# A change to a kernel

A Trainium2 kernel in raw Bass. Each change is traced through the code before it is run; then its result is given, and at the end why.

## The inputs

From the reference program:

~~~python
D_MODEL = 1024
BATCH = 1
SEQ = 512
DEPTH = 2
CHUNK = 64
Q_BLOCK = 128
MEM_LEN = 256
MLA_HEADS = 8
QK_NOPE_DIM = 64
QK_ROPE_DIM = 32
V_HEAD_DIM = 64
Q_LORA_RANK = 256
KV_LORA_RANK = 256
MLA_WIDTH = MLA_HEADS * V_HEAD_DIM
CONV_WIDTH = D_MODEL - MLA_WIDTH
CONV_TAPS = 31
IN_COLS = Q_LORA_RANK + KV_LORA_RANK + QK_ROPE_DIM + 2 * CONV_WIDTH
XA_HEADS = 4
XA_HEAD_DIM = D_MODEL // XA_HEADS
FFN_HIDDEN = ((8 * D_MODEL + 3 * 256 - 1) // (3 * 256)) * 256
ALPHA = (2.0 * DEPTH) ** 0.25
BETA = (8.0 * DEPTH) ** -0.25
ROPE_BASE = 10000.0
LN_EPS = 1e-5
RMS_EPS = 1e-6
DEPTH_2 = 1
HEAD_DIM = 64
ATTN_PAIRS = ((128, 1), (512, 4), (2048, 16))
ATTN_GROUPS = 3
ATTN_HEADS_PER_GROUP = 8
ATTN_BLOCK = 64
ROPE_THETA = 10000.0
RET_HEADS = 8
RET_QK_DIM = 64
RET_V_DIM = 128
RET_CHUNK = 128
MOE_GROUPS = 8
MOE_EXPERTS_PER_GROUP = 8
MOE_N_EXPERTS = MOE_GROUPS * MOE_EXPERTS_PER_GROUP
MOE_TOP_K = 2
MOE_HIDDEN = 512
MOE_BLOCK = 128
NORM_EPS = 1e-6
def setup_inputs(seed=0):
    out = dict(first_inputs(seed))
    for name, value in second_inputs(seed + 1).items():
        if name != "x":
            out[name + "_2"] = value
    return out
def setup_inputs(seed=0):
    import zlib
    import numpy as np
    out = dict(_drawn_inputs(seed))
    spreads = {}
    factors = {'mix_b_in': 4.368,
     'mla_q_norm': 8.0,
     'mla_kv_norm': 8.0,
     'conv_dw_b': 3.391,
     'conv_norm_g': 4.239,
     'conv_norm_b': 5.552,
     'norm_mix_w_2': 2.918,
     'b_branch_gate_2': 8.0,
     'ret_gn_w_2': 5.31,
     'norm_moe_w_2': 2.952,
     'moe_b_group_2': 6.906,
     'moe_b_expert_2': 7.187,
     'norm_final_w_2': 2.786}
    for name, (base, spread) in spreads.items():
        noise = np.random.default_rng([zlib.crc32(name.encode()), seed]).standard_normal(out[name].shape)
        drawn = base * np.exp(spread * noise) if base else spread * noise
        out[name] = jnp.asarray(drawn.astype(out[name].dtype))
    for name, factor in factors.items():
        out[name] = (out[name] * factor).astype(out[name].dtype)
    return out
~~~

## The kernel

This version passes the check below. Parts that the changes do not touch are left out, as marked.

~~~python
from contextlib import ExitStack, nullcontext
import numpy as np
import concourse.bass as bass
from concourse import mybir
F32 = mybir.dt.float32
F32R = mybir.dt.float32r
I32 = mybir.dt.int32
BF16 = mybir.dt.bfloat16
F16 = mybir.dt.float16
ALU = mybir.AluOpType
ACT = mybir.ActivationFunctionType
AX = mybir.AxisListType
P = 128
S = 512
NT = S // P
D = 1024
KD = D // P
# ... lines 18 to 21 left out
HEADS, NOPE, ROPE, VDIM = 8, 64, 32, 64
# ... lines 23 to 26 left out
TAPS = 31
# ... lines 28 to 37 left out
DIL = 4
WINDOWS = ((128, 1), (512, 4), (2048, 16))
RH, RQK, RV = 8, 64, 128
GROUPS, PER_GROUP = 8, 8
EXPERTS = GROUPS * PER_GROUP
# ... lines 43 to 49 left out
FAR = 1024.0
VCOLS = NG * P
PC_LAYER = 1 + 2 * CT + 4 + CT * TAPS + 3 * CT
PC_KR, PC_UA, PC_UG, PC_QN, PC_W = 0, 1, 1 + CT, 1 + 2 * CT, 5 + 2 * CT
# ... lines 54 to 65 left out
    def then_inc(self, semaphore, by):
        return self
class Lane:
# ... lines 69 to 73 left out
    def wait_ge(self, semaphore, value):
        if value and self.seen.get(semaphore, 0) < value:
            self.seen[semaphore] = value
            if self.engine is not None:
                self.engine.wait_ge(self.net.handles[semaphore], value)
    def tick(self, *mark):
        semaphore = f"{self.stage}_{self.name}_done"
        self.count += 1
        self.latest = (semaphore, self.count)
        self.net.note(mark, self.latest)
        return self.net.handles.get(semaphore), 1
    def lands(self, semaphore, *mark):
        self.net.landed[semaphore] = self.net.landed.get(semaphore, 0) + 16
        self.net.note(mark, (semaphore, self.net.landed[semaphore]))
        return self.net.handles.get(semaphore), 16
# ... lines 89 to 92 left out
    def matmul(self, *a, **k):
        return self.engine.matmul(*a, **k) if self.engine is not None else Nothing()
    def transpose(self, *a, **k):
        return self.engine.transpose(*a, **k) if self.engine is not None else Nothing()
    def activation(self, *a, **k):
        return self.engine.activation(*a, **k) if self.engine is not None else Nothing()
# ... lines 99 to 102 left out
    def tensor_tensor(self, *a, **k):
        return self.engine.tensor_tensor(*a, **k) if self.engine is not None else Nothing()
    def scalar_tensor_tensor(self, *a, **k):
        return self.engine.scalar_tensor_tensor(*a, **k) if self.engine is not None else Nothing()
    def tensor_tensor_reduce(self, *a, **k):
        return self.engine.tensor_tensor_reduce(*a, **k) if self.engine is not None else Nothing()
    def tensor_tensor_scan(self, *a, **k):
        return self.engine.tensor_tensor_scan(*a, **k) if self.engine is not None else Nothing()
# ... lines 111 to 120 left out
    def dma_start(self, *a, **k):
        return self.engine.dma_start(*a, **k) if self.engine is not None else Nothing()
# ... lines 123 to 128 left out
class Banks:
    def __init__(self, net):
        self.net, self.free = net, [(n, None) for n in range(8)]
    def take(self, e, *product):
        n, mark = self.free.pop(0)
# ... lines 134 to 139 left out
class Net:
# ... lines 141 to 153 left out
    def at(self, *mark):
        return self.marks.get(mark, (None, 0)) if self.counting else self.marks[mark]
    def bank(self, *product):
        return self.psum[self.bank_of[product]] if product in self.bank_of or not self.counting else self.psum[0]
    def semaphores(self):
        for stage in STAGES:
            for lane in LANES:
                if any(v[0] == f"{stage}_{lane}_done" for v in self.marks.values()):
                    self.semaphore(f"{stage}_{lane}_done")
        for name in self.landed:
            self.semaphore(name)
    def semaphore(self, name):
# ... lines 166 to 169 left out
        at = (self.nc.sbuf_base + 31) // 32 * 32
# ... lines 171 to 174 left out
    def rounded(self, x):
        return bass.AP(self.twins[x.tensor.name], x.offset, x.ap)
    def carve_from(self, offset):
        self.taken = offset
    def carve(self, name, *free, parts=P, dt=F32, twin=False):
        n = int(np.prod(free))
        words = -(-(n if dt in (F32, I32) else (n + 1) // 2) // 8) * 8
        at = self.work_at + 4 * self.taken
        self.taken += words
        assert self.taken <= WORK, self.taken / 256
        t = self.nc.alloc_sbuf_tensor_at(name, [parts, n], dt, offset=at)
        if twin:
            self.twins[t.name] = self.nc.alloc_sbuf_tensor_at(f"{name}_rounded", [parts, n], F32R, offset=at)
        v = t[:, :]
        if len(free) == 2:
            v = v.rearrange("p (a b) -> p a b", a=free[0])
        if len(free) == 3:
            v = v.rearrange("p (a b c) -> p a b c", a=free[0], b=free[1])
        if len(free) == 4:
            v = v.rearrange("p (a b c d) -> p a b c d", a=free[0], b=free[1], c=free[2])
        return v
    def memory(self):
# ... lines 197 to 218 left out
        self.xT = self.sb_twin("xT", [P, KD, S])
# ... lines 220 to 223 left out
        carve, carve_from = self.carve, self.carve_from
# ... lines 225 to 298 left out
        self.ks = [carve(f"ks{j}", NG, S) for j in range(2)]
# ... lines 300 to 341 left out
        self.mT = carve("mT", KD, S, twin=True)
        carve_from(merge_tail)
        self.mT_low = carve("mT_low", KD, S, twin=True)
        self.merge_gates = [carve(f"merge_gates{j}", S) for j in range(4)]
        assert self.taken <= XT_LOW_AT
        W = GROUPS + EXPERTS
        carve_from(ret_at)
        self.hn_low, self.hn_high = carve("hn_low", NT, D, twin=True), carve("hn_high", NT, D, twin=True)
# ... lines 350 to 356 stand in the diff
        self.down8, self.iota64 = carve("down8", 8), carve("iota64", EXPERTS)
        self.logits = carve("logits", NT, W)
# ... lines 359 to 362 left out
        self.extra, self.ends = (carve(n, EXPERTS) for n in ("extra", "ends"))
        self.first_local = carve("first_local", NT, 2)
# ... lines 365 to 371 left out
        self.chosen = [carve(f"chosen{j}", NT, 2, CAP, twin=True) for j in range(2)]
# ... lines 373 to 380 left out
        self.rank, self.wide = (carve(n, NT, EXPERTS) for n in ("rank", "wide"))
# ... lines 382 to 388 stand in the diff
        self.xeT = [carve(f"xeT{j}", KD, 2, CAP) for j in range(2)]
# ... lines 390 to 449 left out
        for half in range(2):
# ... lines 451 to 453 left out
        for half in range(2):
# ... lines 455 to 461 left out
        for half in range(2):
# ... lines 463 to 495 left out
    def load_piece(self, e, n):
        name, slot, marks = self.slots[n]
        w = self.plan[n][1]
        for mark in marks:
            e.wait_ge(*self.at(*mark))
        if n == self.up_pieces[EXPERTS - 1]["moe_w3_2"][0]:
            rows = KD // 2
            to = self.expert_piece(n)
            e.dma_start(to[:, 0:rows, :], w[:, 0:rows, :]).then_inc(*e.lands("last_w3_half_landed", "last_half"))
            e.dma_start(to[:, rows:, :], w[:, rows:, :]).then_inc(*e.lands(f"piece_{name}_landed", "landed", n))
            return
        e.dma_start(self.piece_flat(n).rearrange("p (t n) -> p t n", t=w.shape[1]), w).then_inc(*e.lands(f"piece_{name}_landed", "landed", n))
    def load_first_reused(self, e, n):
        halves = []
        for piece in (n, n + 1):
            name, _, marks = self.slots[piece]
            to, w, rows = self.expert_piece(piece), self.plan[piece][1], self.piece_rows(piece) // 2
            halves.append((piece, f"piece_{name}_landed", marks, to, w, rows))
        e.wait_ge(*self.at("half_used", 0))
        for piece, landed, _, to, w, rows in halves:
            e.dma_start(to[:, 0:rows, :], w[:, 0:rows, :]).then_inc(*e.lands(landed, "half_landed", piece))
        for piece, landed, marks, to, w, rows in halves:
# ... lines 518 to 521 left out
        before = -1 if n == self.early else self.split_rank[n] - 3
# ... lines 523 to 564 left out
    def product(self, e, out, lhs, rhs, kt, first=True, last=True):
# ... lines 566 to 576 left out
    def transposes(self, e, bank, blocks, width=P, lo=0):
# ... lines 578 to 583 left out
        at = slice(half * S // 2, (half + 1) * S // 2)
        return lambda k: (self.xT[:, k, at], self.xT_low[:, k, at])
    def two_by_halves_pe(self, e, n, banks, key, marks):
        for half in range(2):
# ... lines 588 to 618 left out
    def rows_to_T_act(self, e, key, i, dst, parts=(0, 4)):
        for b in parts:
            src = self.bank(key, i, b)[:, :].rearrange("p (j c) -> p j c", j=4)
            e.wait_ge(*self.at(key, "turned", i, b))
            self.high_of(e, dst[:, b:b + 4, i * P:(i + 1) * P], src).then_inc(*e.tick(key, "high", i, b))
    def rows_to_T_dve(self, e, key, i, dst, low, parts=(0, 4)):
        for b in parts:
            src = self.bank(key, i, b)[:, :].rearrange("p (j c) -> p j c", j=4)
# ... lines 627 to 664 left out
    def out_tile_pe(self, e, key, kt, lhs, lhs_ready, half, k0, n, i):
        rows = self.piece_rows(n)
        last = k0 + rows == kt
        bank = self.psum[self.bank_of[key, half, i]] if k0 else self.banks.take(e, key, half, i)
# ... lines 669 to 671 left out
        self.product(e, bank[:, :], lambda k: lhs(k0 + k, i), self.piece_cols(n, 0, BANK), rows,
                     first=(k0 == 0), last=last).then_inc(*e.tick(key, "sum", half, i, k0))
# ... lines 674 to 678 left out
        for half in range(2):
# ... lines 680 to 709 left out
    def project_out_dve(self, e, key, label, kt, scale, normed, x_from, after=None, begun=0, late=0):
        pieces = 2 * len(range(0, kt, SLOT // BANK))
        first = max(pieces // 2, 3 if normed else 0)
# ... lines 713 to 755 left out
        for name, dst, src in (("pos", self.pos_i, a["positions"][0].partition_broadcast(P)),
                               ("freq", self.freq, a["c_freq"]), ("cols", self.cols[:, :], a["cols"]),
                               ("swap_q", self.swap_q[:, :], a["c_swap_q"]), ("mask_q", self.mask_q, a["c_mask_q"])):
# ... lines 759 to 818 left out
        bank = self.banks.take(e, "q_turn", layer, g)
# ... lines 820 to 827 left out
        bank = self.banks.take(e, "q_swap", layer, g)
# ... lines 829 to 833 left out
        bank = self.banks.take(e, "q", layer, h // 2)
# ... lines 835 to 837 left out
        bank = self.banks.take(e, "k", layer, h // 2)
# ... lines 839 to 852 left out
    def head_act(self, e, layer, h):
        rows = slice(h % 2 * NOPE, (h % 2 + 1) * NOPE)
# ... lines 855 to 865 left out
    def head_dve(self, e, layer, h):
        rows = slice(h % 4 * ROPE, (h % 4 + 1) * ROPE)
# ... lines 868 to 883 left out
        l, banks, at = layer, self.banks, self.at
# ... lines 885 to 929 left out
        bank = banks.take(e, "kr_swap", l)
# ... lines 931 to 1005 left out
        bank = self.banks.take(e, "zT", layer, i)
# ... lines 1007 to 1028 left out
    def half_values_pe(self, e, layer, u):
# ... lines 1030 to 1039 left out
        self.product(e, self.bank("mem_v", layer, q, m)[:, 0:2 * P],
                     lambda k: self.memT[:, k0 + k, m * P:(m + 1) * P], lambda k: cols(k0 + k), KD // 2,
                     first=(k0 == 0), last=(k0 > 0)).then_inc(*e.tick("pe", "mem_v", layer, q, m, k0))
# ... lines 1043 to 1068 left out
        l, at = layer, self.at
# ... lines 1070 to 1155 left out
        l, at = layer, self.at
# ... lines 1157 to 1238 left out
        bank = self.bank("zT", layer, i)
# ... lines 1240 to 1279 left out
        l, banks, at = layer, self.banks, self.at
# ... lines 1281 to 1359 left out
        l, at, a = layer, self.at, self.a
# ... lines 1361 to 1404 left out
        l, at = layer, self.at
# ... lines 1406 to 1497 left out
        for half in range(2):
# ... lines 1499 to 1552 left out
        l, at, a = layer, self.at, self.a
# ... lines 1554 to 1587 left out
        l, at = layer, self.at
# ... lines 1589 to 1631 left out
        for mark in ready:
# ... lines 1633 to 1657 left out
        bank = self.bank("a_qk", pair, n)
# ... lines 1659 to 1675 left out
        half, part, label = n // 4, n % 2, "retention gate"
# ... lines 1677 to 1689 left out
    def item_pe(self, e, pair, item):
# ... lines 1691 to 1710 left out
        bank, x = self.banks.take(e, "a_v", pair, n), self.x_tile(n)
        for part, piece in enumerate(self.held):
            rows = self.piece_rows(piece)
            e.wait_ge(*self.piece_ready(piece))
            ins = self.product(e, bank[:, 0:VCOLS], lambda k: x(part * rows + k), self.piece_cols(piece, 0, VCOLS), rows,
                               first=(part == 0), last=(part == 1))
# ... lines 1717 to 1724 left out
        half, label = n // 4, "retention gate"
# ... lines 1726 to 1785 left out
    def attention_pe(self, e):
# ... lines 1787 to 1790 left out
        for n in range(len(steps) + 1):
            first, second, others = self.items_beside(n)
# ... lines 1793 to 1826 left out
        bank = self.banks.take(e, "apT", n, 2)
# ... lines 1828 to 1832 left out
        bank = self.banks.take(e, "ay", pair) if r == 0 else self.bank("ay", pair)
# ... lines 1834 to 1847 left out
    def attention_act(self, e):
        e.begin("attention")
        a, at = self.a, self.at
# ... lines 1851 to 1857 left out
        for n in range(len(steps) + 1):
            first, second, others = self.items_beside(n)
# ... lines 1860 to 1880 left out
        at = 4 * ((2 * n + hh) % 4)
# ... lines 1882 to 1894 left out
    def attention_dve(self, e):
# ... lines 1896 to 1899 left out
        for n in range(len(steps)):
            first, second, others = self.items_beside(n)
# ... lines 1902 to 1941 left out
        for half in range(2):
# ... lines 1943 to 1958 left out
        bank = self.banks.take(e, "rs", h, j)
# ... lines 1960 to 1967 left out
        banks, at = self.banks, self.at
# ... lines 1969 to 1998 left out
        bank = self.banks.take(e, label, c4)
# ... lines 2000 to 2010 left out
        for name, dst, src in (("ahead", self.ahead, a["c_ahead"]), ("behind", self.behind, a["c_behind"]),
                               ("cos", self.cos_r, a["c_cos_a"]),
                               ("sin", self.sin_r, a["c_sin_a"]),
                               ("decays", self.root[:, 0:2, :], a["decays"].partition_broadcast(P))):
            e.dma_start(dst, src).then_inc(*e.lands("side_loads", "r_tables", name))
        self.load_norm(e, "ret_norm", a["ret_gn_w_2"][0], None, "ffn1b", "normed", NT - 1)
    def retention_act(self, e):
        e.begin("retention")
        at = self.at
# ... lines 2020 to 2036 left out
        for half in range(2):
# ... lines 2038 to 2046 left out
        for half in range(2):
# ... lines 2048 to 2056 left out
        for h in range(RH):
# ... lines 2058 to 2060 left out
            for i in range(NT):
                dst = self.head_rows(i, h)
# ... lines 2063 to 2103 left out
        at = (NT - 1 - j) * P
# ... lines 2105 to 2110 left out
    def retention_dve(self, e):
        e.begin("retention")
        at = self.at
# ... lines 2114 to 2153 left out
        for half in range(2):
            rows = self.y_ret[half]
# ... lines 2156 to 2167 left out
        for h in range(RH):
# ... lines 2169 to 2186 left out
            for i in range(NT):
                dst = self.head_rows(i, h)
# ... lines 2189 to 2194 left out
    def retention_pool(self, e):
        e.begin("retention")
        e.dma_start(self.slot_table.rearrange("(b c) o -> b (c o)", c=CAP),
                    self.a["c_no_row"].rearrange("(b c) o -> b (c o)", c=CAP)).then_inc(*e.lands("no_rows", "no_rows"))
# ... lines 2199 to 2214 left out
    def merge_pe(self, e):
        e.begin("merge")
        banks, at = self.banks, self.at
        y_of = {"attention": (lambda k: (self.y_attT[:, k, :], self.y_attT_low[k]), NT, [("ay_split", pair) for pair in range(4)]),
                "retention": (lambda k: (self.y_retT[:, k, :], self.y_retT_low[:, k, :]), KD, self.x_marks("y_retT"))}
        for c0, branch in self.merge_groups():
# ... lines 2221 to 2233 left out
            for c in (c0, c0 + 1):
                bank = banks.take(e, "m_branch", branch, c)
                e.wait_ge(*self.piece_ready(n))
                for mark in ready:
                    e.wait_ge(*at(*mark))
# ... lines 2239 to 2252 left out
        at = self.at
# ... lines 2254 to 2277 left out
        at = self.at
# ... lines 2279 to 2303 left out
        self.project_out_dve(e, "merge_out", "mixer out", KD, 1.0, False, lambda i: ("ffn1b", "normed", i), normed)
# ... lines 2305 to 2335 stand in the diff
            ins = e.transpose(bank[:, 0:P], self.ident[:, :], self.ident[:, :])
        ins.then_inc(*e.tick("pe", key))
        self.banks.give((key,), "pe", key)
# ... lines 2339 to 2345 stand in the diff
    def rows_to_T_pe_f32(self, e, i):
        for b in (0, 4):
            bank = self.banks.take(e, "hnT", i, b)
            e.wait_ge(*self.at("moe_norm", "rms", i))
            self.transposes(e, bank, [self.hn_low[:, i, (b + j) * P:(b + j + 1) * P] for j in range(4)]).then_inc(
                *e.tick("pe", "hnT", i, b))
            self.banks.give(("hnT", i, b), "hnT", i, b)
    def router_act(self, e):
        e.begin("router")
        a, at = self.a, self.at
        e.wait_ge(*at("m_sum", KD - 1))
        for name, dst, src in (("tri", self.tri, a["c_tri"]),
                               ("w", self.router_w, a["router_w"].rearrange("(p t) n -> p t n", p=P)),
                               ("b", self.router_b, a["router_b"].partition_broadcast(P)),
                               ("down", self.down8, a["c_down8"].partition_broadcast(P)),
                               ("assign", self.assign, a["c_assign"]),
                               ("iota", self.iota64, a["c_iota64"].partition_broadcast(P))):
# ... lines 2363 to 2368 stand in the diff
        self.hn_turned_act(e, NT - 1)
# ... lines 2370 to 2372 left out
    def hn_split_dve(self, e, i):
        e.wait_ge(*self.at("pe", "hnT", i, 4))
        e.wait_ge(*self.at("hn_high", i))
        self.low_of(e, self.hn_low[:, i, :], self.hn_low[:, i, :], self.hn_high[:, i, :]).then_inc(*e.tick("hn_split", i))
    def hn_turned_act(self, e, i):
        for b in (0, 4):
            e.wait_ge(*self.at("pe", "hnT", i, b))
            e.activation(self.xT[:, b:b + 4, i * P:(i + 1) * P],
                         self.bank("hnT", i, b)[:, :].rearrange("p (j c) -> p j c", j=4), ACT.Copy).then_inc(
                *e.tick("hnT", i, b))
    def router_pool(self, e):
# ... lines 2384 to 2386 left out
        e.memset(self.ones, 1.0).then_inc(*e.tick("ones"))
        for i in range(NT):
            self.root_pool(e, i, 1, "moe_norm", i)
    def first_best(self, e, out, scores, best):
# ... lines 2391 to 2395 left out
        e.tensor_tensor(self.t8, scores, best.unsqueeze(2).broadcast_to([P, NT, 8]), ALU.is_equal).then_inc(*e.tick())
# ... lines 2397 to 2401 left out
        e.tensor_tensor(out, down, top.unsqueeze(2).broadcast_to([P, NT, 8]), ALU.is_equal).then_inc(*e.tick())
    def row(self, x, n):
        return x.unsqueeze(1).broadcast_to([P, NT, n])
    def router_dve(self, e):
        e.begin("router")
        at = self.at
        W = GROUPS + EXPERTS
        logits, oh_g, ohs, wide = self.logits, self.oh_g, self.ohs, self.wide
        gmax, m1, m2 = self.v4[0], self.v4[3], self.v4[4]
        e.wait_ge(*at("router_tables", "iota"))
        e.tensor_copy(self.spread_room(self.slot_order), self.spread(self.iota64)).then_inc(*e.tick())
        e.wait_ge(*e.own())
        e.tensor_scalar(self.from_far, self.slot_order, -1.0, FAR, ALU.mult, ALU.add).then_inc(*e.tick())
        for i in range(1, NT):
            self.hn_split_dve(e, i)
        e.wait_ge(*at("pe", "router"))
        e.tensor_tensor(logits, self.bank("router")[:, 0:NT * W].rearrange("p (i w) -> p i w", i=NT),
                        self.row(self.router_b, W), ALU.add).then_inc(*e.tick("logits"))
        self.first_best(e, oh_g, logits[:, :, 0:GROUPS], gmax)
        e.wait_ge(*e.own())
        e.tensor_tensor(wide.rearrange("p i (e g) -> p i e g", e=PER_GROUP),
                        logits[:, :, GROUPS:].rearrange("p i (g e) -> p i e g", g=GROUPS),
                        oh_g.unsqueeze(2).broadcast_to([P, NT, PER_GROUP, GROUPS]), ALU.mult).then_inc(*e.tick())
# ... lines 2425 to 2431 left out
        self.first_best(e, ohs[1], s8, m2)
# ... lines 2433 to 2439 stand in the diff
        ranks = self.bank("rank")[:, 0:NT * EXPERTS].rearrange("p (i e) -> p i e", i=NT)
        e.scalar_tensor_tensor(out=self.first_local, in0=self.both[:, :, 0:2], scalar=FAR, in1=ranks[:, :, 0:2],
                               op0=ALU.mult, op1=ALU.subtract).then_inc(*e.tick("first_local"))
        e.wait_ge(*e.own())
        self.chosen_dve(e, 0, self.first_local)
        e.scalar_tensor_tensor(out=self.local.rearrange("p i e -> p (i e)"), in0=self.both.rearrange("p i e -> p (i e)"),
                               scalar=FAR, in1=self.bank("rank")[:, 0:NT * EXPERTS], op0=ALU.mult,
                               op1=ALU.subtract).then_inc(*e.tick("local"))
    def spread(self, slots):
        return slots.rearrange("p (a d b) -> p d b a", a=4, d=2)
    def spread_room(self, columns):
        return columns.rearrange("p (d b a) -> p d b a", d=2, b=8)
    def ranked_dve(self, e):
        rank, gmax, m1, m2, d_ = self.rank, self.v4[0], self.v4[3], self.v4[4], self.v4[5]
        e.tensor_tensor(self.g8, self.logits[:, :, 0:GROUPS], gmax.unsqueeze(2).broadcast_to([P, NT, 8]),
                        ALU.subtract).then_inc(*e.tick("g8"))
        e.tensor_tensor(d_, m2, m1, ALU.subtract).then_inc(*e.tick("apart"))
        e.tensor_copy(rank.rearrange("p i e -> p (i e)"), self.bank("rank")[:, 0:NT * EXPERTS]).then_inc(
            *e.tick("rank_copied"))
    def counts_dve(self, e):
        at = self.at
        ends, extra = self.ends, self.extra
        count = self.bank("count")[:, 0:EXPERTS]
        e.wait_ge(*at("pe", "count"))
        e.tensor_scalar(extra, count, float(CAP), None, ALU.is_gt).then_inc(*e.tick())
        for m in range(2, S // CAP):
            e.wait_ge(*e.own())
# ... lines 2467 to 2473 stand in the diff
        e.wait_ge(*e.own())
        e.tensor_tensor(self.e15, ends.unsqueeze(1).broadcast_to([P, MORE, EXPERTS]),
                        self.iota64[:, 0:MORE].unsqueeze(2).broadcast_to([P, MORE, EXPERTS]), ALU.is_le).then_inc(*e.tick())
        e.wait_ge(*e.own())
        e.tensor_reduce(self.more_f[:, 0:MORE], self.e15, AX.X, ALU.add).then_inc(*e.tick())
        e.wait_ge(*e.own())
        e.tensor_scalar(self.more_f[:, 0:MORE], self.more_f[:, 0:MORE], float(EXPERTS - 1), None, ALU.min).then_inc(*e.tick())
        e.wait_ge(*e.own())
        e.tensor_copy(self.more_f[:, MORE:MORE + 1], ends[:, EXPERTS - 1:EXPERTS]).then_inc(*e.tick())
        e.wait_ge(*e.own())
        e.tensor_copy(self.more_i, self.more_f).then_inc(*e.tick("more"))
    def gates_dve(self, e):
        at = self.at
# ... lines 2487 to 2504 left out
    def picks_dve(self, e, n):
        pick = self.picks[n]
        e.wait_ge(*e.own())
        e.tensor_tensor(pick.rearrange("p i (g e) -> p i g e", g=GROUPS),
                        self.oh_g.unsqueeze(3).broadcast_to([P, NT, GROUPS, PER_GROUP]),
                        self.ohs[n].unsqueeze(2).broadcast_to([P, NT, GROUPS, PER_GROUP]), ALU.mult).then_inc(*e.tick())
        self.picked_dve(e, self.v4[7 + 2 * n], n, self.rank)
        self.picked_dve(e, self.v4[8 + 2 * n], n, self.row(self.iota64, EXPERTS))
    def slots_dve(self, e, n):
        rk, ex, bg, fl = self.v4[7 + 2 * n], self.v4[8 + 2 * n], self.v4[11], self.v4[12]
        self.picked_dve(e, bg, n, self.row(self.begins, EXPERTS))
        e.wait_ge(*e.own())
        e.tensor_scalar(fl, rk, float(CAP), None, ALU.is_ge).then_inc(*e.tick())
        e.wait_ge(*e.own())
        e.scalar_tensor_tensor(out=bg, in0=bg, scalar=float(EXPERTS - 1), in1=ex, op0=ALU.add,
                               op1=ALU.subtract).then_inc(*e.tick())
        e.wait_ge(*e.own())
        e.tensor_tensor(bg, bg, fl, ALU.mult).then_inc(*e.tick())
        e.wait_ge(*e.own())
        e.tensor_tensor(bg, bg, ex, ALU.add).then_inc(*e.tick())
        e.wait_ge(*e.own())
        e.scalar_tensor_tensor(out=self.slot_f[n], in0=bg, scalar=float(CAP), in1=rk, op0=ALU.mult,
# ... lines 2527 to 2540 stand in the diff
                                   start=(i == 0 and part == 0), stop=(i == NT - 1 and part == 1))
            ins.then_inc(*e.tick("pe", "rows", q, half))
            self.banks.give(("rows", q, half), "rows", q, half)
    def rows_T_pe(self, e, q):
        for half in range(2):
            bank = self.banks.take(e, "xeT", q, half)
            e.wait_ge(*self.at("rows", q, half))
            self.transposes(e, bank, [self.rows[:, half * BANK + j * P:half * BANK + (j + 1) * P] for j in range(4)]
                            ).then_inc(*e.tick("pe", "xeT", q, half))
            self.banks.give(("xeT", q, half), "xeT", q, half)
    def hidden_pe(self, e, n, wg, wu):
        self.banks.take(e, "hidden", n)
        for half in range(2):
# ... lines 2554 to 2560 left out
        bank, x = self.bank("hidden", n), self.xeT[n // 2 % 2]
# ... lines 2562 to 2569 left out
    def hidden_T_pe(self, e, n):
        bank = self.banks.take(e, "ehidT", n)
        e.wait_ge(*self.at("hidden", n))
        self.transposes(e, bank, [self.hids[n % 2][:, j * P:(j + 1) * P] for j in range(EH // P)], CAP, CAP).then_inc(
            *e.tick("pe", "ehidT", n))
        self.banks.give(("ehidT", n), "ehidT", n)
    def out_pe(self, e, n, wd):
        bank, hT = self.banks.take(e, "out", n), self.ehidT[n % 2]
# ... lines 2578 to 2586 left out
    def upper(self, pieces):
        views = [self.expert_piece(p) for p in pieces]
        rows = KD // len(views)
        return lambda k: views[k // rows][:, k % rows, :]
    def experts_pe(self, e):
# ... lines 2592 to 2602 left out
        self.add_slot("12", h12, high[1], high[2])
        self.add_slot("xT", self.xT[:, :, :].rearrange("p k s -> p (k s)"), ("pe", "router"))
# ... lines 2605 to 2629 stand in the diff
        self.upper_pe(e, last - 1)
        self.last_upper_pe(e, last)
        self.lower_pe(e, last - 1)
        self.hidden_T_pe(e, last)
        self.lower_pe(e, last)
# ... lines 2635 to 2638 left out
        for half in range(2):
# ... lines 2640 to 2648 left out
    def slot_index_pe(self, e):
        bank = self.banks.take(e, "slot_index")
        e.wait_ge(*self.at("slot_rows"))
        e.transpose(bank[:, 0:BLOCKS], self.slot_rows.rearrange("b h c -> b (h c)"), self.ident[0:BLOCKS, 0:BLOCKS]).then_inc(
            *e.tick("pe", "slot_index"))
        self.banks.give(("slot_index",), "slot_index")
    def upper_pe(self, e, ex):
        gate, up = self.up_pieces[ex]["moe_w1_2"], self.up_pieces[ex]["moe_w3_2"]
        for piece in gate + up:
            e.wait_ge(*self.at("landed", piece))
        self.hidden_pe(e, ex, self.upper(gate), self.upper(up))
        for piece in gate + up:
            self.release(e, piece)
    def lower_pe(self, e, ex):
        d = self.down_pieces[ex]
# ... lines 2664 to 2671 stand in the diff
    def silu_act(self, e, n):
        e.wait_ge(*self.at("pe", "hidden", n))
        if n >= 2:
            e.wait_ge(*self.at("hidden", n - 2))
        e.activation(self.silus[n % 2], self.bank("hidden", n)[0:CAP, :], ACT.Silu).then_inc(*e.tick("e_silu", n))
    def hidden_T_act(self, e, n):
        e.wait_ge(*self.at("pe", "ehidT", n))
        e.activation(self.ehidT[n % 2].rearrange("p a b -> p (a b)"), self.bank("ehidT", n)[:, 0:4 * CAP],
                     ACT.Copy).then_inc(*e.tick("ehidT", n))
    def out_act(self, e, n):
        e.wait_ge(*self.at("pe", "out", n))
        if n >= OUTS:
            e.wait_ge(*self.at("stored", n - OUTS))
        else:
            e.wait_ge(*self.at("slots", 1))
        e.activation(self.outs[n % OUTS], self.bank("out", n)[:, :], ACT.Copy).then_inc(*e.tick("out", n))
    def out_pool(self, e, n, semaphore):
# ... lines 2689 to 2691 left out
        e.indirect_dma_start(out=self.y_rows[:, :], in_=self.outs[n % OUTS], in_offset=None,
                             out_offset=bass.IndirectOffsetOnAxis(ap=self.slot_index[:, n:n + 1], axis=0),
                             bounds_check=2 * 2 * S - 1, oob_is_err=False).then_inc(
            *e.lands(f"{semaphore}{n % OUTS}", "stored", n))
    def experts_pool(self, e):
        e.begin("experts")
        e.wait_ge(*self.at("no_rows"))
        e.wait_ge(*self.at("router_tables", "iota"))
# ... lines 2700 to 2706 left out
        for at in range(2 * NT):
# ... lines 2708 to 2717 left out
        e.activation(self.v4[5], self.v4[5], ACT.Exp).then_inc(*e.tick("apart_exp"))
    def experts_act(self, e):
# ... lines 2720 to 2738 stand in the diff
        self.silu_act(e, last - 1)
        self.hidden_T_act(e, last - 1)
        self.silu_act(e, last)
        self.hidden_T_act(e, last)
        self.out_act(e, last - 1)
        self.out_act(e, last)
    def rows_T_dve(self, e, q):
        for half in range(2):
            e.wait_ge(*self.at("pe", "xeT", q, half))
            e.tensor_copy(self.xeT[q % 2][:, 4 * half:4 * half + 4, :, :].rearrange("p a b c -> p (a b c)"),
                          self.bank("xeT", q, half)[:, :]).then_inc(*e.tick("xeT", q, half))
    def hidden_dve(self, e, n):
        e.wait_ge(*self.at("e_silu", n))
        if n >= 2:
            e.wait_ge(*self.at("pe", "ehidT", n - 2))
        out = self.hids[n % 2].rearrange("p (t a) -> p t a", t=EH // P)
        silu, up = (v.rearrange("p (a t) -> p t a", t=EH // P)
                    for v in (self.silus[n % 2], self.bank("hidden", n)[CAP:2 * CAP, :]))
        e.tensor_tensor(out, silu, up, ALU.mult).then_inc(
            *e.tick("hidden", n))
    def slot_index_dve(self, e):
        e.wait_ge(*self.at("slot_table"))
        for half in range(2):
            e.tensor_scalar(self.spread_room(self.slot_rows[:, half, :]), self.spread(self.slots_in), float(half), None,
                            ALU.add).then_inc(*(e.tick("slot_rows") if half else e.tick()))
        e.wait_ge(*self.at("pe", "slot_index"))
# ... lines 2765 to 2793 stand in the diff
        for j in range(MORE):
            n = EXPERTS + j
            if j % 2 == 0:
                self.gather_pe(e, n // 2)
                self.rows_T_pe(e, n // 2)
# ... lines 2799 to 2811 left out
    def more_dve(self, e):
        e.begin("more")
        for j in range(MORE):
            n = EXPERTS + j
            if j % 2 == 0:
                self.more_chosen_dve(e, n)
                self.rows_T_dve(e, n // 2)
            self.hidden_dve(e, n)
    def chosen_dve(self, e, q, local):
        for i in range(NT):
# ... lines 2822 to 2828 stand in the diff
        for n in (first, first + 1):
            base = float(n * CAP)
            for i in range(NT):
                ch, tmp = self.chosen[q % 2][:, i, n - first, :], self.e15[:, i, 0:CAP]
                e.wait_ge(*e.own())
                e.tensor_scalar(self.rounded(ch), self.slot_order, base, self.slot_f[0][:, i:i + 1], ALU.add,
                                ALU.is_equal).then_inc(*e.tick())
                e.wait_ge(*e.own())
# ... lines 2837 to 2843 stand in the diff
            self.out_pool(e, EXPERTS + j, "more_sent")
    def more_sp(self, e):
        for j in range(MORE):
            for n, (view, name) in enumerate(zip(self.more_views, ("moe_w1_2", "moe_w3_2", "moe_w2_2"))):
# ... lines 2848 to 2854 left out
                src = w[bass.ds(ex, 1), :, :].rearrange("o (p t) n -> p (o t) n", p=P)
                e.dma_start(view, src).then_inc(
# ... lines 2857 to 2859 left out
        before, latest = dict(e.seen), e.latest
# ... lines 2861 to 2868 left out
    def combine_act(self, e):
        e.begin("combine")
        e.wait_ge(*self.at("pe", "rows", EXPERTS // 2 - 1, 1))
# ... lines 2872 to 3009 left out
        for lo, half in blocks:
# ... lines 3011 to 3097 left out
~~~

## The check

Each version is built for the chip and then run in the instruction-level simulator with its race detector on. The run must end, and the outputs must be finite and agree with the reference within bounds. A version can fail by a data race, a semaphore race, a deadlock, NaN or inf, wrong values, a read of memory that it has not written, or a refusal by the build. The simulator fills memory that was never written with NaN and refuses most reads of bytes that still belong to an earlier tile. The race detector takes semaphore waits and drains, with what follows from them, as order. Queue order serves between TensorE's matmuls and transposes, except in the row-tile case below; on another engine it does not order a compute instruction's write after an earlier compute instruction's read, whatever the distance. It also counts as data races, when nothing orders them, two engines on one PSUM bank and 32-partition quadrant, reads included; two matmuls from different row tiles of one tiling mode into one bank and quadrant; and two Pool instructions in which different Q7 cores both read or both write the same 16 partitions, the cores being counted from each operand's start partition. A wait on an engine's compute instruction covers its earlier compute instructions. Most reads of SBUF or PSUM bytes last written under another tensor's name are refused, padding included.

## Change 1, to the kernel above

~~~diff
--- before.py
+++ after.py
@@ -350,7 +350,7 @@
         rows_at = self.taken
         assert rows_at == merge_tail
         carve_from(merge_tail + KD * S)
-        self.tri, self.ones = carve("tri", P), carve("ones", P)
+        self.tri, self.ones = (carve(n, P, twin=True) for n in ("tri", "ones"))
         router_at = self.taken
         self.router_w = carve("router_w", KD, W)
         self.router_b = carve("router_b", W)
@@ -382,7 +382,7 @@
         carve_from(0)
         self.outs = [carve(f"outs{j}", BANK) for j in range(OUTS - 1)]
         self.ehidT = [carve(f"ehidT{j}", EH // P, CAP) for j in range(2)]
-        self.both, self.local = (carve(n, NT, EXPERTS) for n in ("both", "local"))
+        self.both, self.local = carve("both", NT, EXPERTS, twin=True), carve("local", NT, EXPERTS)
         assert self.taken <= SLOT
         carve_from(rows_at)
         self.rows = carve("rows", D)
@@ -2305,31 +2305,39 @@
     def router_pe(self, e):
         e.begin("router")
         banks, at = self.banks, self.at
-        W = GROUPS + EXPERTS
         bank = banks.take(e, "router")
         e.wait_ge(*at("router_tables", "iota"))
         for i in range(NT):
             if i % 2 == 0:
                 self.rows_to_T_pe_f32(e, 2 + i // 2)
-            for b in (0, 4):
-                e.wait_ge(*at("hnT", i, b))
-            for k in range(KD):
-                ins = e.matmul(bank[:, i * W:(i + 1) * W], self.xT[:, k, i * P:(i + 1) * P], self.router_w[:, k, :],
-                               start=(k == 0), stop=(k == KD - 1))
-            ins.then_inc(*(e.tick("pe", "router") if i == NT - 1 else e.tick()))
+            if i != 2:
+                self.logits_pe(e, bank, i, range(KD))
+            if i == 1:
+                self.logits_pe(e, bank, 2, range(KD // 4))
+            if i == 2:
+                self.logits_pe(e, bank, 2, range(KD // 4, KD))
         banks.give(("router",), "logits")
         self.keep_busy_pe(e, "busy_routing", 50)
         bank = banks.take(e, "rank")
         e.wait_ge(*at("both"))
-        e.wait_ge(*at("ones"))
-        both = self.both.rearrange("p i e -> p (i e)")
-        e.matmul(bank[:, 0:NT * EXPERTS], self.tri, both, start=True, stop=False).then_inc(*e.tick())
+        e.wait_ge(*at("counting_units", "tri"))
+        e.wait_ge(*at("counting_units", "ones"))
+        both, ones = self.rounded(self.both.rearrange("p i e -> p (i e)")), self.rounded(self.ones)
+        e.matmul(bank[:, 0:NT * EXPERTS], self.rounded(self.tri), both, start=True, stop=False).then_inc(*e.tick())
         for n in range(1, NT):
-            ins = e.matmul(bank[:, n * EXPERTS:NT * EXPERTS], self.ones, both[:, 0:(NT - n) * EXPERTS], start=False,
+            ins = e.matmul(bank[:, n * EXPERTS:NT * EXPERTS], ones, both[:, 0:(NT - n) * EXPERTS], start=False,
                            stop=(n == NT - 1))
         ins.then_inc(*e.tick("pe", "rank"))
         banks.give(("rank",), "rank_copied")
-        self.keep_busy_pe(e, "busy_ranked", 12)
+        self.count_pe(e)
+    def logits_pe(self, e, bank, i, ks):
+        W = GROUPS + EXPERTS
+        for b in (0, 4):
+            e.wait_ge(*self.at("hnT", i, b))
+        for k in ks:
+            ins = e.matmul(bank[:, i * W:(i + 1) * W], self.xT[:, k, i * P:(i + 1) * P], self.router_w[:, k, :],
+                           start=(k == 0), stop=(k == KD - 1))
+        ins.then_inc(*(e.tick("pe", "router") if (i, ks[-1]) == (NT - 1, KD - 1) else e.tick()))
     def keep_busy_pe(self, e, key, count):
         bank = self.banks.take(e, key)
         for _ in range(count):
@@ -2339,7 +2347,7 @@
     def count_pe(self, e):
         bank = self.banks.take(e, "count")
         for j in range(NT):
-            ins = e.matmul(bank[:, 0:EXPERTS], self.ones, self.both[:, j, :], start=(j == 0),
+            ins = e.matmul(bank[:, 0:EXPERTS], self.rounded(self.ones), self.rounded(self.both[:, j, :]), start=(j == 0),
                            stop=(j == NT - 1))
         ins.then_inc(*e.tick("pe", "count"))
         self.banks.give(("count",), "counted")
@@ -2363,6 +2371,10 @@
             e.dma_start(dst, src).then_inc(*e.lands("side_loads", "router_tables", name))
         for i in range(NT):
             self.square_act(e, i, self.hn_high[:, i, :], "moe_norm", ("merge_out", "added", 1, i))
+            if i == 0:
+                for name, units, mark in (("tri", self.tri, ("router_tables", "tri")), ("ones", self.ones, ("ones",))):
+                    e.wait_ge(*at(*mark))
+                    e.activation(self.rounded(units), units, ACT.Copy).then_inc(*e.tick("counting_units", name))
             if i:
                 self.hn_turned_act(e, i - 1)
                 self.hn_high_act(e, i - 1)
@@ -2433,7 +2445,7 @@
         e.wait_ge(*e.own())
         e.tensor_tensor(self.t8, ohs[0], ohs[1], ALU.add).then_inc(*e.tick())
         e.wait_ge(*e.own())
-        e.tensor_tensor(self.both.rearrange("p i (g e) -> p i g e", g=GROUPS),
+        e.tensor_tensor(self.rounded(self.both.rearrange("p i (g e) -> p i g e", g=GROUPS)),
                         oh_g.unsqueeze(3).broadcast_to([P, NT, GROUPS, PER_GROUP]),
                         self.t8.unsqueeze(2).broadcast_to([P, NT, GROUPS, PER_GROUP]), ALU.mult).then_inc(*e.tick("both"))
         e.wait_ge(*at("pe", "rank"))
@@ -2467,7 +2479,7 @@
             e.scalar_tensor_tensor(out=extra, in0=count, scalar=float(m * CAP), in1=extra, op0=ALU.is_gt,
                                    op1=ALU.add).then_inc(*(e.tick("counted") if m == S // CAP - 1 else e.tick()))
         e.wait_ge(*e.own())
-        e.wait_ge(*at("ones"))
+        e.wait_ge(*at("counting_units", "ones"))
         e.tensor_tensor_scan(ends, self.ones[:, 0:EXPERTS], extra, 0.0, ALU.mult, ALU.add).then_inc(*e.tick())
         e.wait_ge(*e.own())
         e.tensor_tensor(self.begins, ends, extra, ALU.subtract).then_inc(*e.tick())
@@ -2527,14 +2539,14 @@
                                op1=ALU.add).then_inc(*e.tick())
         e.wait_ge(*e.own())
         e.tensor_copy(self.slot_i[n], self.slot_f[n]).then_inc(*e.tick("slots", n))
-    def gather_pe(self, e, q):
+    def gather_pe(self, e, q, halves=(0, 1)):
         ch = self.chosen[q % 2]
-        for half in range(2):
+        for half in halves:
             bank = self.banks.take(e, "rows", q, half)
-            e.wait_ge(*self.at("chosen", q))
             for i in range(NT):
                 e.wait_ge(*self.at("hn_split", i))
             for i in range(NT):
+                e.wait_ge(*self.at("chosen", q, i))
                 for part, hn in enumerate((self.hn_high, self.hn_low)):
                     ins = e.matmul(bank[:, :], self.rounded(ch[:, i, :, :].rearrange("p a c -> p (a c)")),
                                    self.rounded(hn[:, i, half * BANK:(half + 1) * BANK]),
@@ -2605,25 +2617,30 @@
         assert len(self.slots) == self.dense + FIRST_PIECES
         self.gather_pe(e, 0)
         self.rows_T_pe(e, 0)
-        self.count_pe(e)
         self.upper_pe(e, 0)
         self.upper_pe(e, 1)
         self.hidden_T_pe(e, 0)
+        self.gather_pe(e, 1)
         self.lower_pe(e, 0)
-        self.gather_pe(e, 1)
+        self.hidden_T_pe(e, 1)
         self.rows_T_pe(e, 1)
-        self.hidden_T_pe(e, 1)
         self.lower_pe(e, 1)
-        for n in range(3, EXPERTS - 1):
-            if n % 2 == 0:
-                self.gather_pe(e, n // 2)
+        self.upper_pe(e, 2)
+        self.gather_pe(e, 2, (0,))
+        self.hidden_T_pe(e, 2)
+        self.gather_pe(e, 2, (1,))
+        self.lower_pe(e, 2)
+        self.slot_index_pe(e)
+        self.upper_pe(e, 3)
+        self.rows_T_pe(e, 2)
+        self.hidden_T_pe(e, 3)
+        for n in range(5, EXPERTS - 1):
             self.upper_pe(e, n - 1)
             if n % 2 == 0:
                 self.rows_T_pe(e, n // 2)
-            if n == 5:
-                self.slot_index_pe(e)
-            if n > 3:
-                self.lower_pe(e, n - 2)
+            self.lower_pe(e, n - 2)
+            if n % 2:
+                self.gather_pe(e, (n + 1) // 2)
             self.hidden_T_pe(e, n - 1)
         last = EXPERTS - 1
         self.lower_pe(e, last - 2)
@@ -2664,8 +2681,8 @@
         e.wait_ge(*self.at("landed", d))
         self.out_pe(e, ex, self.expert_piece(d))
         self.release(e, d)
-    def rows_act(self, e, q):
-        for half in range(2):
+    def rows_act(self, e, q, halves=(0, 1)):
+        for half in halves:
             e.wait_ge(*self.at("pe", "rows", q, half))
             e.activation(self.rows[:, half * BANK:(half + 1) * BANK], self.bank("rows", q, half)[:, :],
                          ACT.Copy).then_inc(*e.tick("rows", q, half))
@@ -2720,19 +2737,25 @@
         e.begin("experts")
         self.rows_act(e, 0)
         self.silu_act(e, 0)
+        self.silu_act(e, 1)
         self.hidden_T_act(e, 0)
-        self.silu_act(e, 1)
+        self.rows_act(e, 1)
         self.out_act(e, 0)
-        self.rows_act(e, 1)
         self.hidden_T_act(e, 1)
         self.out_act(e, 1)
         self.gates_act(e)
-        for n in range(3, EXPERTS - 1):
-            if n % 2 == 0:
-                self.rows_act(e, n // 2)
+        self.silu_act(e, 2)
+        self.rows_act(e, 2, (0,))
+        self.hidden_T_act(e, 2)
+        self.rows_act(e, 2, (1,))
+        self.out_act(e, 2)
+        self.silu_act(e, 3)
+        self.hidden_T_act(e, 3)
+        for n in range(5, EXPERTS - 1):
             self.silu_act(e, n - 1)
-            if n > 3:
-                self.out_act(e, n - 2)
+            self.out_act(e, n - 2)
+            if n % 2:
+                self.rows_act(e, (n + 1) // 2)
             self.hidden_T_act(e, n - 1)
         last = EXPERTS - 1
         self.out_act(e, last - 2)
@@ -2765,29 +2788,32 @@
         e.tensor_copy(self.slot_index, self.bank("slot_index")[:, 0:BLOCKS]).then_inc(*e.tick("slot_index"))
     def experts_dve(self, e):
         e.begin("experts")
-        for n in range(EXPERTS + 1):
-            if 0 < n < EXPERTS and n % 2 == 0:
-                e.wait_ge(*self.at("local"))
-                if n >= 4:
-                    e.wait_ge(*self.at("pe", "rows", n // 2 - 2, 1))
-                self.chosen_dve(e, n // 2, self.local[:, :, n:n + 2])
-            if n == 0:
-                self.ranked_dve(e)
-                self.picks_dve(e, 0)
-                self.picks_dve(e, 1)
-            if n >= 1:
-                self.hidden_dve(e, n - 1)
-            if n < EXPERTS and n % 2 == 0:
+        self.ranked_dve(e)
+        self.picks_dve(e, 0)
+        self.rows_T_dve(e, 0)
+        self.picks_dve(e, 1)
+        self.counts_dve(e)
+        self.slots_dve(e, 0)
+        self.hidden_dve(e, 0)
+        self.slots_dve(e, 1)
+        self.later_chosen_dve(e, 1)
+        self.hidden_dve(e, 1)
+        self.rows_T_dve(e, 1)
+        for n in range(3, EXPERTS + 1):
+            if n % 2 and n + 1 < EXPERTS:
+                self.later_chosen_dve(e, (n + 1) // 2)
+            self.hidden_dve(e, n - 1)
+            if n % 2 == 0 and n < EXPERTS:
                 self.rows_T_dve(e, n // 2)
-            if n == 0:
-                self.counts_dve(e)
-                self.slots_dve(e, 0)
-            if n == 1:
-                self.slots_dve(e, 1)
-            if n == 4:
+            if n == 3:
                 self.slot_index_dve(e)
             if n == 5:
                 self.gates_dve(e)
+    def later_chosen_dve(self, e, q):
+        e.wait_ge(*self.at("local"))
+        if q >= 2:
+            e.wait_ge(*self.at("pe", "rows", q - 2, 1))
+        self.chosen_dve(e, q, self.local[:, :, 2 * q:2 * q + 2])
     def more_pe(self, e):
         e.begin("more")
         views = self.more_views
@@ -2822,7 +2848,7 @@
             e.tensor_tensor(self.rounded(self.chosen[q % 2][:, i, :, :]),
                             self.from_far.unsqueeze(1).broadcast_to([P, 2, CAP]),
                             local[:, i, :].unsqueeze(2).broadcast_to([P, 2, CAP]),
-                            ALU.is_equal).then_inc(*(e.tick("chosen", q) if i == NT - 1 else e.tick()))
+                            ALU.is_equal).then_inc(*e.tick("chosen", q, i))
     def more_chosen_dve(self, e, first):
         q = first // 2
         e.wait_ge(*self.at("pe", "rows", q - 2, 1))
@@ -2837,7 +2863,7 @@
                 e.tensor_scalar(tmp, self.slot_order, base, self.slot_f[1][:, i:i + 1], ALU.add, ALU.is_equal).then_inc(*e.tick())
                 e.wait_ge(*e.own())
                 e.tensor_tensor(self.rounded(ch), self.rounded(ch).bitcast(F32), tmp, ALU.add).then_inc(
-                    *(e.tick("chosen", q) if (n, i) == (first + 1, NT - 1) else e.tick()))
+                    *(e.tick("chosen", q, i) if n == first + 1 else e.tick()))
     def more_pool(self, e):
         e.begin("more")
         for j in range(MORE):
~~~

### Trace

1. The hunks, in order:
 - `tri`, `ones`: carved with F32R twins, names `tri_rounded` and `ones_rounded`, same bytes.
 - `both`: gains a twin, `local` stays plain.
 - `router_pe`: logits of tile 2 split into k 0..1 and k 2..7; rank matmuls read twins; `busy_ranked` goes; `count_pe` moves here.
 - `count_pe`: twin operands.
 - `router_act`: two in-place ACT copies into twins, waits on ("router_tables","tri") and ("ones",).
 - `router_dve`: `both` written through its twin.
 - `counts_dve`: waits on ("counting_units","ones").
 - `gather_pe`: takes `halves`, waits per ("chosen", q, i).
 - `experts_pe`, `rows_act`, `experts_act`, `experts_dve`: new order, with `later_chosen_dve`.
 - `chosen_dve`, `more_chosen_dve`: marks per tile.

2. Space: a twin is allocated at the same `offset=at`, and `taken` moves once. The growth is zero.

3. Logits split. Trips: i=0 transposes tile 2, then logits 0; i=1 does logits 1, then tile 2 with k in 0..1; i=2 transposes tile 3, then tile 2 with k 2..7; i=3 does logits 3. Does another `start` fall inside the open group of tile 2? Only the transposes of tile 3 come between, and they take other banks because `router` is given only after the loop. The PSUM page of the Trainium skill says a first matmul's flag clears only its own bank's bits. Group 2 therefore survives. The mark ("pe","router") is set at (3, 7) only. The wait on ("hnT", 2, b) is met by `hn_turned_act(e, 2)` at ACT trip i=3, which needs `merge_out` and the transposes already issued. No cycle.

4. Count bank. Call `count` take 0. Then rows00=1, rows01=2, xeT00=3, xeT01=4, hidden0=5, hidden1=6, ehidT0=7, rows10=8. With eight banks in rotation, take 8 waits for "counted". DVE reaches `counts_dve` after `rows_T_dve(e, 0)`, which needs only takes 3 and 4. Closed. Further: out0=10, ehidT1=11, xeT1=12,13, out1=14, hidden2=15, rows20=16, ehidT2=17, rows21=18 (waits out0), out2=19, slot_index=20, hidden3=21, xeT20=22 (waits out1), ehidT3=24 (waits rows20). ACT issues each of these evacuations before it needs the later product.

5. Shared buffers in the new order. `rows` is one buffer: `rows_act` q waits for `pe rows q`, issued after `rows_T_pe` q-1 on every trip (q=1, q=2, and q=3 at n=5). `ehidT[n % 2]`: `hidden_T_pe(2)` follows `lower_pe(0)`, `hidden_T_pe(4)` follows `lower_pe(2)`. `xeT[q % 2]`: `rows_T_pe(2)` follows `upper_pe(1)`. `chosen[q % 2]`: `later_chosen_dve` waits for `pe rows q-2, 1`. Last trips: n=61 gathers q=31, n=62 turns it, and DVE's n=63 does not ask for q=32. These close.

6. ACT/DVE order at the head of `experts`. PE: hidden_T 0, gather 1, lower 0. ACT: hidden_T 0, rows 1, out 0. `out_act(0)` waits for ("slots", 1), set on DVE after `hidden_dve(0)`, which needs only `e_silu 0`. `slot_index_dve` at n=3 needs `pe slot_index`, after `lower_pe(2)`; that needs `ehidT 2` on ACT, which needs `hidden 2`, done just before on DVE. No cycle is printed.

7. The new ACT waits. `router_act` issues six loads in a row, "tri", "w", "b", "down", "assign", "iota", each with `e.lands("side_loads", "router_tables", name)`. Let the semaphore count before them be B. `lands` adds 16 each time, so the mark of "tri" is B+16 and of "iota" B+96. All six are issued before the first `square_act`. Does `wait_ge(side_loads, B+16)` identify the tri load? The DMA page of the Trainium skill says completion is not FIFO per issuing queue and that, with two DMAs in flight on one semaphore, the lower threshold can be met by the later one's increments, so bytes may be stale. With the five other loads outstanding, "b" or "down" can supply the 16 counts while `tri` is landing.

8. Can something printed order the loads first? Between the last `dma_start` and the wait stands only `square_act(0)`, with a wait on ("merge_out","added",1,0), a mark that has nothing to do with the loads. ACT itself waits nowhere for "iota" there. The printed waits of PE, DVE and Pool all name "iota", the last of the group, where B+96 needs every one of the six. The new wait is on the first. Different increments can meet it. Its consequence is also that the Copy reads `tri` unordered with the DMA. The "ones" wait is on a Pool tick and is sound.

9. Twin names. Step 2 gives twins separate tensors at one address. `both` is written as `self.rounded(...)`, under `both_rounded`. Then `first_local` reads `in0=self.both[:, :, 0:2]` and `local` reads `self.both`, both under the name `both`. Likewise the scan reads `self.ones[:, 0:EXPERTS]` after ACT wrote `ones_rounded`. By the stated check, most reads of bytes last written under another name are refused. `more_chosen_dve` avoids exactly this with `self.rounded(ch).bitcast(F32)`. This is a second fault, met on DVE after the `rank` matmuls, so later than the ACT wait, on which those matmuls depend through "counting_units".

10. Operand legality: `tri`, `ones` and `both` hold 0/1 and small integers, so rounding loses nothing. The matmul operands are F32R on both sides. The in-place ACT copy reads and writes the same elements.

11. Weighing. The earliest fault is the intermediate wait on `side_loads` with six loads in flight, present on every schedule since no order exists among them; it comes before the refused reads of `both` and `ones`. The engine reorder itself appears sound. The forecast is a semaphore race, with the read under another name as the next candidate.

Verdict before the run: it fails with a semaphore race (chance of passing: 10 in 100).

### Result

The version failed with a semaphore race.

~~~text
SemaphoreRace: Activation (I-16637) waits for semaphore $154 side_loads >= 208, which can be met by Activation (I-16628) (incremented it to 208) and also by Activation (I-16633) (incremented it to 288): on hardware the wait may pass after either.
~~~

## Trying a fix

Steps 7 and 8 found it: 208 is the `tri` load's mark (I-16628), and 288 is reached by `iota` (I-16633), five increments of 16 later. Waiting for `iota` counts all six loads. Step 9's reads of `both` and `ones` need their twins' names.

~~~diff
--- before.py
+++ after.py
@@ -2373,5 +2373,5 @@
             self.square_act(e, i, self.hn_high[:, i, :], "moe_norm", ("merge_out", "added", 1, i))
             if i == 0:
-                for name, units, mark in (("tri", self.tri, ("router_tables", "tri")), ("ones", self.ones, ("ones",))):
+                for name, units, mark in (("tri", self.tri, ("router_tables", "iota")), ("ones", self.ones, ("ones",))):
                     e.wait_ge(*at(*mark))
                     e.activation(self.rounded(units), units, ACT.Copy).then_inc(*e.tick("counting_units", name))
@@ -2451,9 +2451,9 @@
         e.wait_ge(*at("pe", "rank"))
         ranks = self.bank("rank")[:, 0:NT * EXPERTS].rearrange("p (i e) -> p i e", i=NT)
-        e.scalar_tensor_tensor(out=self.first_local, in0=self.both[:, :, 0:2], scalar=FAR, in1=ranks[:, :, 0:2],
+        e.scalar_tensor_tensor(out=self.first_local, in0=self.rounded(self.both[:, :, 0:2]).bitcast(F32), scalar=FAR, in1=ranks[:, :, 0:2],
                                op0=ALU.mult, op1=ALU.subtract).then_inc(*e.tick("first_local"))
         e.wait_ge(*e.own())
         self.chosen_dve(e, 0, self.first_local)
-        e.scalar_tensor_tensor(out=self.local.rearrange("p i e -> p (i e)"), in0=self.both.rearrange("p i e -> p (i e)"),
+        e.scalar_tensor_tensor(out=self.local.rearrange("p i e -> p (i e)"), in0=self.rounded(self.both.rearrange("p i e -> p (i e)")).bitcast(F32),
                                scalar=FAR, in1=self.bank("rank")[:, 0:NT * EXPERTS], op0=ALU.mult,
                                op1=ALU.subtract).then_inc(*e.tick("local"))
@@ -2481,5 +2481,5 @@
         e.wait_ge(*e.own())
         e.wait_ge(*at("counting_units", "ones"))
-        e.tensor_tensor_scan(ends, self.ones[:, 0:EXPERTS], extra, 0.0, ALU.mult, ALU.add).then_inc(*e.tick())
+        e.tensor_tensor_scan(ends, self.rounded(self.ones[:, 0:EXPERTS]).bitcast(F32), extra, 0.0, ALU.mult, ALU.add).then_inc(*e.tick())
         e.wait_ge(*e.own())
         e.tensor_tensor(self.begins, ends, extra, ALU.subtract).then_inc(*e.tick())
~~~

The ACT wait now asks for 288, the count that needs all six loads, as the waits of PE and DVE on `iota` already do. The loads are issued before it, so it cannot deadlock. The three DVE reads use the names last written, with the values 0 and 1 kept exactly. No space or bank take is added. What remains is a fault in the new order of the experts, which the race may have hidden, or a left-out plain read. Chance of passing: 77 in 100.

The patched version passed the check.

The pass confirms that a wait for the full count of the group removes the semaphore race, and that the new order holds in the simulator; no chip ran it. The patch cures the fault. It also keeps the ACT copies behind five loads that they do not read. The three reads through twins were not run alone, so the run does not prove that each was needed.

## Why change 1 failed

The DMA page of the Trainium skill gives the rule: completion is not FIFO, and two DMAs in flight on one semaphore can let a lower threshold pass early. Before the change, the `tri` matmul came behind a printed wait on the last load of the group, whose count needs all six. A chip could be harmed: the Copy may read stale `tri` and spoil the ranks (not run).

The trace in hindsight. The forecast was right, by the real cause. Steps 7 and 8 decided it.

Step 4's "which needs only takes 3 and 4" holds for the waits in `rows_T_dve` itself. The transposes in those banks also wait for ("rows", 0, half), which ACT reads out of takes 1 and 2. These too come before take 8, so its conclusion stands.

Step 4's last sentence is too wide: ACT does not evacuate every bank in that list. The `xeT` and `slot_index` banks are read out by DVE, in `rows_T_dve` and `slot_index_dve`.

Step 4 also rests on left-out lines of `Banks` and `out_pe`, and step 8 on the unprinted body of `square_act`.

Step 9's second fault, reads of `both` and `ones` under the old names, was not reached by the failing run. The patched version does not have it: those three reads go through `self.rounded(...).bitcast(F32)`. Its pass supports the reordering of steps 3 to 6 in the simulator.

To carry over. When a change adds a wait on one DMA of a group that shares a semaphore, check whether a DMA that the wait does not count can be in flight at that wait. If one can, wait for a count that needs every DMA that may have incremented the semaphore by then, or give the load a semaphore of its own. An increment ordered after the wait, or after the increments that the wait counts, does no harm.
